# A change to a kernel

A Trainium2 kernel in raw Bass. Each change is traced through the code before it is run; then its result is given, and at the end why.

## The inputs

From the reference program:

~~~python
D_MODEL = 1024
BATCH = 1
SEQ = 512
DEPTH = 1
DEC_BATCH = 8
DEC_SEQ = 8
PAST_LEN = 1024
PAGE_SIZE = 128
H_NSA = 8
DK = 64
G_KV = 2
HPG = H_NSA // G_KV
KV_SLOTS = 4
CMP_STRIDE = 16
CMP_BLOCK = 2 * CMP_STRIDE
SLC_BLOCK = 64
N_SELECT = 16
WINDOW = 512
Q_BLOCK = 128
H_GLA = 4
DK_GLA = 64
DV_GLA = 128
GATE_RANK = 16
GATE_TAU = 16.0
GLA_CHUNK = 64
N_BUCKETS = 32
MAX_DISTANCE = 128
PEER_HEADS = 8
N_KEYS = 128
N_EXPERTS = N_KEYS * N_KEYS
PEER_QDIM = 256
PEER_TOPK = 16
PEER_BLOCK = 128
EPS = 1e-6
NEG = -1e30
FORCE = 1e4
IN_SIZES = (H_NSA * DK,) + (G_KV * DK,) * 6 + (3 * H_NSA, H_GLA * DK_GLA, H_GLA * DK_GLA, H_GLA * DV_GLA, GATE_RANK, H_GLA * DV_GLA)
D_IN = sum(IN_SIZES)
D_MIX = H_NSA * DK + H_GLA * DV_GLA
kernel_name = 'hybrid_nsa_gla_peer_step'
~~~

The reference program's inputs, by name, type and shape:

~~~text
x_prompt: float32 [1, 512, 1024]
x_sample: float32 [8, 8, 1024]
cache_kv: float32 [80, 128, 4, 2, 64]
cache_win: float32 [8, 512, 2, 2, 64]
state_gla: float32 [8, 4, 64, 128]
page_table: int32 [8, 8]
norm1_g: float32 [1024]
w_in: float32 [1024, 2856]
qn_g: float32 [64]
kn_cmp_g: float32 [64]
kn_slc_g: float32 [64]
kn_win_g: float32 [64]
cmp_w_pos: float32 [2, 2, 32]
cmp_proj: float32 [2, 2, 64, 64]
rel_bias: float32 [32, 8]
nsa_gate_b: float32 [24]
nsa_out_g: float32 [512]
gla_a_up: float32 [16, 256]
gla_a_b: float32 [256]
gla_out_g: float32 [128]
w_out: float32 [1024, 1024]
norm2_g: float32 [1024]
peer_wq: float32 [1024, 2048]
peer_qn_g: float32 [256]
peer_k1: float32 [8, 128, 128]
peer_k2: float32 [8, 128, 128]
peer_u: float32 [16384, 1024]
peer_v: float32 [16384, 1024]
~~~

## The kernel

This version passes the check below. Parts that the changes do not touch are left out, as marked.

~~~python
from contextlib import ExitStack
import numpy as np
import concourse.bass as bass
from concourse import mybir
ALU = mybir.AluOpType
ACT = mybir.ActivationFunctionType
F32 = mybir.dt.float32
F32R = mybir.dt.float32r
BF16 = mybir.dt.bfloat16
I32 = mybir.dt.int32
U32 = mybir.dt.uint32
X = mybir.AxisListType.X
P = 128
D = 1024
KD = D // P
SEQ = 512
DEC_B, DEC_T = 8, 8
NT = SEQ // P + 1
TOK = NT * P
# ... lines 20 to 22 left out
H, DK, G, HPG = 8, 64, 2, 4
# ... lines 24 to 26 left out
HG, DKG, DVG, RANK = 4, 64, 128, 16
TAU = 16.0
NB, MAXD = 32, 128
PH, NKEY, PQ, TOPK = 8, 128, 256, 16
# ... lines 31 to 36 left out
COL = {}
for _n, _s in SIZES.items():
    COL[_n] = sum(SIZES[m] for m in list(SIZES)[:list(SIZES).index(_n)])
# ... lines 40 to 45 left out
def part(S, name, lo=0, hi=NT):
# ... lines 47 to 49 left out
def sb(nc, ctx, name, shape, dt=F32):
    return ctx.enter_context(nc.sbuf_tensor(name, shape, dt))
def load_start(nc, S):
# ... lines 53 to 55 left out
    with nc.Block() as block:
        @block.sync
        def _(sp):
            n = 0
            for i, (_, src) in enumerate(rows):
                sp.dma_start(S.gains[:, i, :], src.partition_broadcast(P)).then_inc(s_in, 16)
            sp.dma_start(S.ident[:], S.c_ident[:, :]).then_inc(s_in, 16)
            sp.dma_start(S.iota[:], S.c_iota[:, :]).then_inc(s_in, 16)
            sp.dma_start(S.x[:, 0:4, :], S.x_prompt[0].rearrange("(t p) d -> p t d", p=P)).then_inc(s_in, 16)
            sp.wait_ge(s_zero, 1)
            sp.dma_start(S.x[0:64, 4, :], S.x_sample.rearrange("b t d -> (b t) d")).then_inc(s_in, 16)
            sp.wait_ge(s_in, 16 * (len(rows) + 4))
        @block.vector
        def _(dve):
            dve.memset(S.x[:, 4, :], 0.0).then_inc(s_zero, 1)
            dve.memset(S.ones[:], 1.0)
# ... lines 72 to 84 left out
            def _(sp):
                with nc.allow_non_contiguous_dma(reason="1024 gains, one per partition and chunk"):
                    sp.dma_start(gcol[:], gain.rearrange("(k p) -> p k", p=P)).then_inc(s_g, 16)
# ... lines 88 to 101 left out
            def _(dve):
                dve.wait_ge(s_sum, 1)
                dve.tensor_scalar(stat[:, 1, :], stat[:, 0, :], 1.0 / D, EPS, ALU.mult, ALU.add)
                dve.drain()
                dve.reciprocal(stat[:, 1, :], stat[:, 1, :]).then_inc(s_ms, 1)
                dve.wait_ge(s_rs, 1)
                for t in range(NT):
                    dve.tensor_scalar(xn[:, t, :], x[:, t, :], stat[:, 0, t:t + 1], None, ALU.mult).then_inc(s_xn, 1)
            @block.tensor
            def _(pe):
                pe.wait_ge(s_xn, NT)
                for k in range(KD):
                    if k >= 4:
                        pe.wait_ge(s_ev, k - 3)
                    for t in range(NT):
                        last = pe.transpose(S.ps2[:, k % 4, t * P:(t + 1) * P], xn[:, t, k * P:(k + 1) * P], S.ident[:])
                    last.then_inc(s_tr, 1)
def project_in(nc, S):
    with ExitStack() as ctx:
# ... lines 121 to 125 left out
            def _(sp):
                for k in range(KD):
                    sp.dma_start(w[:, k, :], S.w_in[k * P:(k + 1) * P, :]).then_inc(s_w, 16)
# ... lines 129 to 131 left out
        with nc.Block() as block:
            @block.tensor
            def _(pe):
                pe.wait_ge(s_w, 16 * KD)
                with pe.Fori(0, PCH) as c:
                    for t in range(NT):
                        pe.wait_ge(s_free, c * NT + t + 1)
                        for k in range(KD):
                            mm = pe.matmul(S.ps[:, t, 0:PCW], hT[:, k, t * P:(t + 1) * P],
                                           w[:, k, bass.ds(c * PCW, PCW)], start=(k == 0), stop=(k == KD - 1))
                        mm.then_inc(s_mm, 1)
            @block.vector
            def _(dve):
                dve.sem_inc(s_free, NT)
                with dve.Fori(0, PCH) as c:
                    for t in range(NT):
                        dve.wait_ge(s_mm, c * NT + t + 1)
                        dve.tensor_copy(S.pj[:, t, bass.ds(c * PCW, PCW)], S.ps[:, t, 0:PCW]).then_inc(s_free, 1)
def head_norms(nc, S):
    with ExitStack() as ctx:
# ... lines 152 to 154 left out
        gb = sb(nc, ctx, "gate_b", [P, 3 * H])
# ... lines 156 to 161 left out
        q, ks, kw = part(S, "q"), part(S, "ks"), part(S, "kw")
        with nc.Block() as block:
            @block.sync
            def _(sp):
                sp.dma_start(gb[:], S.nsa_gate_b.partition_broadcast(P)).then_inc(s_gb, 16)
# ... lines 167 to 179 left out
            def _(dve):
# ... lines 181 to 190 left out
                dve.tensor_tensor(S.gates[:], part(S, "gate"),
                                  gb[:].unsqueeze(1).to_broadcast([P, NT, 3 * H]), ALU.add).then_inc(s_zg, 1)
# ... lines 193 to 207 left out
            def _(act):
                act.wait_ge(s_inv, 1)
                act.activation(rs[:], ms[:], ACT.Sqrt).then_inc(s_rs, 1)
                act.wait_ge(s_zg, 1)
                act.activation(S.gate_hj[:].rearrange("p (h j) -> p j h", j=3),
                               S.gates[:, NT - 1, :].rearrange("p (j h) -> p j h", j=3), ACT.Sigmoid)
                act.drain()
                act.activation(S.gates[:], S.gates[:], ACT.Sigmoid)
def setup_buffers(nc, S, ctx):
    S.relb = sb(nc, ctx, "relb", [NB + 1, H])
    S.onehot = sb(nc, ctx, "bucket_onehot", [NB + 1, LVEC])
    S.wpos = sb(nc, ctx, "wpos", [P, 4, 2])
    S.msub = sb(nc, ctx, "msub", [P, NSUB])
    S.flips = sb(nc, ctx, "flips", [P, 2, P])
    S.s_bias_in = nc.alloc_semaphore("bias_inputs_loaded")
# ... lines 223 to 234 left out
def attention_setup(nc, S):
    with ExitStack() as ctx:
# ... lines 237 to 257 left out
        with nc.Block() as block:
            @block.sync
            def _(sp):
# ... lines 261 to 264 left out
                sp.dma_start(flipped[:], bass.AP(S.rv_t, DMAX - 384 - (P - 1), [[1, P], [LVEC, H], [1, 512]])).then_inc(s_t, 16)
# ... lines 266 to 298 left out
            def _(act):
                for i in (0, 2, 4):
                    act.wait_ge(s_tr, i + 1)
                    act.activation(targets[i], S.ps2[:, i % 2, 0:TOK], ACT.Copy).then_inc(s_ea, 1)
# ... lines 303 to 324 left out
def prompt_compress(nc, S):
    N, T = 31, 4
    with ExitStack() as ctx:
# ... lines 328 to 330 left out
        st = sb(nc, ctx, "pc_st", [N, 2, G])
# ... lines 332 to 337 left out
        with nc.Block() as block:
            @block.tensor
            def _(pe):
# ... lines 341 to 354 left out
                pe.transpose(S.ps[:, 3, 0:N], kc[:].rearrange("p g e -> p (g e)"), S.ident[0:N, 0:N]).then_inc(s_pe, 1)
            @block.vector
            def _(dve):
# ... lines 358 to 375 left out
                dve.tensor_tensor(kc[:], kc[:], S.gains[0:N, 3:4, :].to_broadcast([N, G, DK]), ALU.mult).then_inc(s_ve, 1)
# ... lines 377 to 379 left out
            def _(act):
                act.wait_ge(s_ve, 2)
                act.activation(st[:, 1, :], st[:, 0, :], ACT.Sqrt).then_inc(s_rt, 1)
def prompt_attention(nc, S):
# ... lines 384 to 386 left out
    with ExitStack() as ctx:
# ... lines 388 to 391 left out
        st = sb(nc, ctx, "pa_st", [P, 4, 4])
# ... lines 393 to 403 left out
        with nc.Block() as block:
# ... lines 405 to 447 left out
            def _(dve):
# ... lines 449 to 481 left out
                with dve.Fori(0, HPG) as j:
                    dve.tensor_copy(q[:], S.qT[:, bass.ds(j, 1), 0:SEQ].rearrange("p a n -> p (a n)")).then_inc(s_q, 1)
# ... lines 484 to 510 left out
def sample_attention(nc, S):
    NC, K1, KW = 63, PAST + DEC_T, WIN + DEC_T
    NSLC = 17
    with ExitStack() as ctx:
# ... lines 515 to 533 left out
        st = sb(nc, ctx, "sa_st", [P, 12])
# ... lines 535 to 553 left out
        with nc.Block() as block:
            @block.sync
            def _(sp):
                sp.dma_start(pt[:], S.page_table.rearrange("b n -> (b n)").unsqueeze(0)).then_inc(m["pages_loaded"], 16)
                sp.wait_ge(m["pages_loaded"], 16)
                with sp.Fori(0, 2) as rr:
                    for par in range(2):
                        s_ld = m["even_loaded"] if par == 0 else m["odd_loaded"]
                        sp.wait_ge(m["round_read"], rr * 2 + par + 1)
                        for bb in range(2):
                            b = rr * 4 + par * 2 + bb
                            for n in range(NPAGE):
                                page = sp.value_load(pt[0:1, bass.ds(b * NPAGE + n, 1)], min_val=0,
                                                     max_val=S.cache_kv.shape[0] - 1)
                                sp.dma_start(kv[:, par, bb, n, :],
                                             S.cache_kv[bass.ds(page, 1)].rearrange("a p s g d -> p (a s g d)")).then_inc(s_ld, 16)
                            sp.dma_start(wn[:, par, bb, :, :],
                                         S.cache_win[bass.ds(b, 1)].rearrange("a (n p) s g d -> p (a n) (s g d)", p=P)).then_inc(s_ld, 16)
                            sp.dma_start(vn[:, par, bb, 0, :],
                                         S.kv_sample[bass.ds(b, 1), :, 3].rearrange("a t g d -> t (a g d)")).then_inc(s_ld, 16)
                            sp.dma_start(vn[:, par, bb, 1, :],
                                         S.win_sample[bass.ds(b, 1), WIN - DEC_T:WIN, 1].rearrange("a t g d -> t (a g d)")).then_inc(s_ld, 16)
            @block.tensor
            def _(pe):
                with pe.Fori(0, 2) as rr:
                    for par in range(2):
# ... lines 580 to 628 left out
                        pe.transpose(S.ps[0:NC, 4, 256:384], lc[:], S.ident[:]).then_inc(m["cmp_turned"], 1)
# ... lines 630 to 662 left out
            def _(dve):
                dve.sem_inc(m["round_read"], 2)
                dve.memset(pext[:], 0.0)
                with dve.Fori(0, 2) as rr:
                    for par in range(2):
                        r1 = rr * 2 + par + 1
                        b0 = rr * 4 + par * 2
                        for bb in range(2):
                            at = (b0 + bb) * DEC_T + SEQ
                            dve.tensor_copy(q[:, bb], S.qT[:, :, bass.ds(at, DEC_T)])
                            dve.tensor_copy(kT[:, bb, PAST:K1], S.ksT[:, bass.ds(at, DEC_T)])
                            dve.tensor_copy(wT[:, bb, WIN:KW], S.kwT[:, bass.ds(at, DEC_T)])
# ... lines 675 to 696 left out
                        dve.tensor_tensor(kcv, kcv, kst[:, 1, :].unsqueeze(2).to_broadcast([NC, 4, DK]), ALU.mult)
                        dve.drain()
                        dve.tensor_tensor(kcv, kcv, S.gains[0:NC, 3:4, :].to_broadcast([NC, 4, DK]), ALU.mult).then_inc(m["kc_normed"], 1)
# ... lines 700 to 736 left out
                        dve.tensor_tensor(lsv, lsv, sel[:, 2, 0:16].unsqueeze(2).to_broadcast([P, 16, 64]), ALU.add)
# ... lines 738 to 751 left out
                        dve.tensor_tensor(st[:, 8:10], st[:, 8:10], S.grow[:, bass.ds(rr * 2 + par, 1), 1:3].rearrange("p a n -> p (a n)"), ALU.mult)
                        dve.wait_ge(m["values_ready"], r1)
                        dve.wait_ge(m["out_free"], r1)
                        dve.tensor_tensor(o[:], S.ps[:, 7, 0:DK], S.grow[:, bass.ds(rr * 2 + par, 1), 0:1].rearrange("p a n -> p (a n)").to_broadcast([P, DK]), ALU.mult)
# ... lines 756 to 760 left out
            def _(act):
                with act.Fori(0, 2) as rr:
                    for par in range(2):
# ... lines 764 to 772 left out
                        act.activation(lc[:], lc[:], ACT.Exp, bias=st[:, 0:1], accum_out=st[:, 1:2]).then_inc(m["cmp_exp"], 1)
                        act.wait_ge(m["logits_ready"], r1)
                        act.activation(ls[:], ls[:], ACT.Exp, bias=st[:, 6:7], accum_out=st[:, 7:8])
                        act.activation(lw[:], lw[:], ACT.Exp, bias=st[:, 4:5], accum_out=st[:, 5:6]).then_inc(m["exp_ready"], 1)
# ... lines 777 to 784 left out
            def _(pool):
                pool.sem_inc(m["out_free"], 1)
                with pool.Fori(0, 4) as r:
                    pool.wait_ge(m["out_ready"], r + 1)
                    for bb in range(2):
                        pool.dma_start(S.osa_dram[bass.ds(r * 2 + bb, 1)].rearrange("a t h d -> (a h) t d"),
# ... lines 791 to 797 left out
def gla_inputs(nc, S):
    with ExitStack() as ctx:
        aup = sb(nc, ctx, "gi_aup", [RANK, HG * DKG])
# ... lines 801 to 811 left out
        blocks = [(S.gq[:, p, :], COL["qg"] + p * P) for p in range(2)] + [(S.gk[:, p, :], COL["kg"] + p * P) for p in range(2)]
        with nc.Block() as block:
            @block.sync
            def _(sp):
                sp.dma_start(aup[:], S.gla_a_up[:, :]).then_inc(s_ld, 16)
                with nc.allow_non_contiguous_dma(reason="256 decay biases, one per partition"):
                    sp.dma_start(ab[:], S.gla_a_b.rearrange("(a p) -> p a", p=P)).then_inc(s_ld, 16)
                sp.dma_start(reset[:], S.c_reset.partition_broadcast(P)).then_inc(s_ld, 16)
                sp.dma_start(S.gmask[:], S.c_gmask.rearrange("a p n -> p a n")).then_inc(s_ld, 16)
                sp.dma_start(S.seqof[:], S.c_seqof[:, :]).then_inc(s_ld, 16)
                for p in range(2):
                    sp.dma_start(S.gs[:, p], S.state_gla.rearrange("b (a h) k v -> a (h k) b v", a=2)[p]).then_inc(s_ld, 16)
            @block.tensor
            def _(pe):
                for t in range(NT):
                    tr = pe.transpose(S.ps2[0:RANK, 0, t * P:(t + 1) * P],
                                      S.pj[:, t, COL["al"]:COL["al"] + RANK], S.ident[:])
                tr.then_inc(s_tr, 1)
                for i, (_, c) in enumerate(blocks):
                    if i >= 1:
                        pe.wait_ge(s_mv, i + 1)
                    for t in range(NT):
                        tr = pe.transpose(S.ps2[:, 1, t * P:(t + 1) * P], S.pj[:, t, c:c + P], S.ident[:])
# ... lines 835 to 838 left out
                    mm = pe.matmul(S.ps2[:, 2 + p, 512:TOK], aup[:, p * P:(p + 1) * P], alT[:, 512:TOK], start=True, stop=True)
                mm.then_inc(s_zm, 1)
            @block.vector
            def _(dve):
                dve.wait_ge(s_tr, 1)
                dve.tensor_copy(alT[:], S.ps2[0:RANK, 0, 0:TOK]).then_inc(s_mv, 1)
                for i, (dst, _) in enumerate(blocks):
                    dve.wait_ge(s_tr, i + 2)
                    dve.tensor_copy(dst, S.ps2[:, 1, 0:TOK]).then_inc(s_mv, 1)
                dve.wait_ge(s_zm, 1)
                for p in range(2):
                    dve.tensor_scalar(z[:, p, :], S.ps2[:, 2 + p, 0:TOK], ab[:, p:p + 1], None, ALU.add)
                dve.drain().then_inc(s_z, 1)
                dve.wait_ge(s_ln, 1)
                dve.scalar_tensor_tensor(z[:], z[:], 0.0, e[:], ALU.min, ALU.subtract)
                dve.drain()
                dve.tensor_scalar(z[:], z[:], 1.0 / TAU, None, ALU.mult)
                dve.drain()
                for p in range(2):
                    dve.tensor_tensor_scan(S.gb[:, p, :], reset[:], z[:, p, :], 0.0, ALU.mult, ALU.add)
            @block.scalar
            def _(act):
                act.wait_ge(s_z, 1)
                act.activation(e[:], z[:], ACT.Abs)
                act.drain()
                act.activation(e[:], e[:], ACT.Exp, scale=-1.0)
                act.drain()
# ... lines 866 to 891 stand in the diff
        s_sv = nc.alloc_semaphore("gc_state_ready")
        s_vb = nc.alloc_semaphore("gc_split_values_ready")
        s_kv = nc.alloc_semaphore("gc_sample_state_summed")
# ... lines 895 to 980 stand in the diff
                    for h in range(2):
                        hv = V + (2 * a + h) * DVG
                        dve.tensor_tensor(vb[:, h], S.pj[:, CH, hv:hv + DVG].unsqueeze(1).to_broadcast([P, DEC_B, DVG]),
                                          S.seqof[:].unsqueeze(2).to_broadcast([P, DEC_B, DVG]), ALU.mult)
# ... lines 985 to 1025 stand in the diff
                    for h in range(2):
                        for w in range(2):
                            mm = pe.matmul(out[64 * h:64 * h + 64, w * 512:(w + 1) * 512], keT[:, a, 64 * h:64 * h + 64],
                                           vb[:, h, 4 * w:4 * w + 4, :].rearrange("p b v -> p (b v)"), start=True, stop=True)
                    mm.then_inc(s_kv, 1)
            @block.sync
            def _(sp):
                sp.wait_ge(s_sv, CH)
                sp.dma_start(S.gla_prompt[0].rearrange("(a h) k v -> (h k) a v", a=2), st[:]).then_inc(s_out, 16)
                sp.wait_ge(s_new, 1)
                for a in range(2):
                    sp.dma_start(S.gla_sample.rearrange("b (a h) k v -> a (h k) b v", a=2)[a], S.gs[:, a]).then_inc(s_out, 16)
                sp.wait_ge(s_out, 48)
                sp.wait_ge(S.s_kv_out, 16 * (4 + DEC_B))
def gla_finish(nc, S):
    with ExitStack() as ctx:
        sq = sb(nc, ctx, "gf_sq", [P, NT, HG * DVG])
        gain = sb(nc, ctx, "gf_gain", [P, DVG])
        st = sb(nc, ctx, "gf_st", [P, 2, NT, HG])
        s_ld = nc.alloc_semaphore("gf_loaded")
        s_inv = nc.alloc_semaphore("gf_inverse_ready")
        s_rt = nc.alloc_semaphore("gf_root_ready")
        o4 = S.ogla.rearrange("p t (h v) -> p t h v", h=HG)
        q4 = sq[:].rearrange("p t (h v) -> p t h v", h=HG)
        with nc.Block() as block:
            @block.sync
            def _(sp):
                sp.dma_start(gain[:], S.gla_out_g.partition_broadcast(P)).then_inc(s_ld, 16)
            @block.vector
            def _(dve):
                dve.tensor_tensor(sq[:], S.ogla, S.ogla, ALU.mult)
# ... lines 1057 to 1059 left out
                dve.tensor_scalar(st[:, 0], st[:, 0], 1.0 / DVG, EPS, ALU.mult, ALU.add)
# ... lines 1061 to 1063 left out
                dve.tensor_tensor(o4, o4, st[:, 1].unsqueeze(3).to_broadcast([P, NT, HG, DVG]), ALU.mult)
                dve.drain()
                dve.wait_ge(s_ld, 16)
                dve.tensor_tensor(o4, o4, gain[:].unsqueeze(1).unsqueeze(1).to_broadcast([P, NT, HG, DVG]), ALU.mult)
                dve.wait_ge(s_rt, 2)
                dve.drain()
                dve.tensor_tensor(S.ogla, S.ogla, sq[:], ALU.mult)
            @block.scalar
            def _(act):
                act.wait_ge(s_inv, 1)
                act.activation(st[:, 1], st[:, 0], ACT.Sqrt).then_inc(s_rt, 1)
                act.activation(sq[:], part(S, "rg"), ACT.Silu).then_inc(s_rt, 1)
def mix_out(nc, S):
    with ExitStack() as ctx:
# ... lines 1078 to 1080 left out
        st = sb(nc, ctx, "mo_st", [P, 2, NT])
# ... lines 1082 to 1093 left out
        with nc.Block() as block:
            @block.sync
            def _(sp):
                with nc.allow_non_contiguous_dma(reason="512 gains, one per partition and chunk"):
                    sp.dma_start(gcol[:, 0:4], S.nsa_out_g.rearrange("(k p) -> p k", p=P)).then_inc(s_g, 16)
                sp.dma_start(S.x1[:, 0:4, :], S.x_prompt[0].rearrange("(t p) d -> p t d", p=P)).then_inc(s_w, 16)
                for k in range(KD):
                    sp.dma_start(w[:, k, :], S.w_out[k * P:(k + 1) * P, :]).then_inc(s_w, 16)
                sp.wait_ge(s_z, 1)
                sp.dma_start(S.x1[0:64, 4, :], S.x_sample.rearrange("b t d -> (b t) d")).then_inc(s_w, 16)
# ... lines 1104 to 1117 left out
            def _(dve):
# ... lines 1119 to 1129 left out
                with dve.Fori(0, 2) as c:
                    for t in range(NT):
                        dve.wait_ge(s_mm, c * NT + t + 1)
                        x = S.x1[:, t, bass.ds(c * 512, 512)]
                        dve.tensor_tensor(x, S.ps[:, t, :], x, ALU.add).then_inc(s_free, 1)
            @block.tensor
            def _(pe):
                pe.wait_ge(s_xn, 1)
                for k in range(KD):
                    if k >= 4:
                        pe.wait_ge(s_ev, k - 3)
                    for t in range(NT):
                        tr = pe.transpose(S.ps2[:, k % 4, t * P:(t + 1) * P], S.mix[:, t, k * P:(k + 1) * P], S.ident[:])
# ... lines 1143 to 1145 left out
                with pe.Fori(0, 2) as c:
                    for t in range(NT):
                        pe.wait_ge(s_free, c * NT + t + 1)
                        for k in range(KD):
                            mm = pe.matmul(S.ps[:, t, :], mixT[:, k, t * P:(t + 1) * P], w[:, k, bass.ds(c * 512, 512)],
                                           start=(k == 0), stop=(k == KD - 1))
                        mm.then_inc(s_mm, 1)
ROWS = [P] * (NT - 1) + [DEC_B * DEC_T]
GONE = -3e38
def peer_select(nc, S):
    HALF = PQ // 2
    with ExitStack() as ctx:
# ... lines 1158 to 1186 left out
        s_sv = nc.alloc_semaphore("ps_scores_moved")
        score = S.ps[:, 4:7, :].rearrange("p a (b n) -> p (a b) n", b=2)
        with nc.Block() as block:
            @block.sync
            def _(sp):
                with nc.allow_non_contiguous_dma(reason="256 gains, one per partition and half"):
                    sp.dma_start(gcol[:], S.peer_qn_g.rearrange("(a p) -> p a", p=P)).then_inc(s_g, 16)
                with sp.Fori(0, PH // 2) as i:
                    for par in range(2):
                        h = i * 2 + par
                        sp.wait_ge(s_sv, h + 1)
                        sp.dma_start(wq[:, par], S.peer_wq[:, bass.ds(h * PQ, PQ)].rearrange("(k p) n -> p k n", p=P)).then_inc(s_ld[par], 16)
                        sp.dma_start(kk[:, par, 0], S.peer_k1[bass.ds(h, 1)].rearrange("a k d -> (a k) d")).then_inc(s_ld[par], 16)
                        sp.dma_start(kk[:, par, 1], S.peer_k2[bass.ds(h, 1)].rearrange("a k d -> (a k) d")).then_inc(s_ld[par], 16)
            @block.tensor
            def _(pe):
                with pe.Fori(0, PH // 2) as i:
                    for par in range(2):
                        n = i * 2 + par + 1
                        pe.wait_ge(s_ld[par], (i + 1) * 48)
                        for a in range(2):
                            for lo, hi in ((0, SEQ), (SEQ, NTOK)):
# ... lines 1209 to 1211 left out
                        for a in range(2):
                            tr = pe.transpose(S.ps[:, 1, (a + 2) * P:(a + 3) * P], kk[:, par, a], S.ident[:])
                        tr.then_inc(s_q, 1)
                        pe.wait_ge(s_sv, n + 1)
# ... lines 1216 to 1229 left out
            def _(act):
                act.wait_ge(s_g, 16)
                with act.Fori(0, PH) as h:
                    act.wait_ge(s_q, h + 1)
                    act.activation(sq[:], S.ps2[:, 0:2, 0:NTOK], ACT.Square).then_inc(s_sq, 1)
                    for a in range(2):
                        act.activation(qg[:, a, :], S.ps2[:, a, 0:NTOK], ACT.Copy, scale=gcol[:, a:a + 1])
                    act.drain().then_inc(s_qg, 1)
                    act.activation(kT[:], S.ps[:, 1, 256:512].rearrange("p (a n) -> p a n", a=2), ACT.Copy).then_inc(s_ke, 1)
                    act.wait_ge(s_iv, h + 1)
                    act.activation(rs[:, 1, :], rs[:, 0, :], ACT.Sqrt).then_inc(s_rt, 1)
            @block.vector
            def _(dve):
# ... lines 1243 to 1247 left out
                dve.sem_inc(s_sv, 2)
# ... lines 1249 to 1256 left out
                def head(h, more):
# ... lines 1258 to 1262 left out
                    dve.drain().then_inc(s_sv, 1)
# ... lines 1264 to 1307 left out
def peer_gates(nc, S):
    with ExitStack() as ctx:
        s1 = sb(nc, ctx, "pg_sum", [P, NT * PH])
        s_df = nc.alloc_semaphore("pg_shifted")
        s_ex = nc.alloc_semaphore("pg_exp_ready")
# ... lines 1313 to 1317 left out
        with nc.Block() as block:
            @block.vector
            def _(dve):
                dve.tensor_tensor(S.gate16[:], b3, b3[:, :, 0:1].to_broadcast([P, NT * PH, TOPK]), ALU.subtract).then_inc(s_df, 1)
                dve.wait_ge(s_ex, 1)
                dve.tensor_reduce(s1[:], S.gate16[:], X, ALU.add)
                dve.drain()
                dve.reciprocal(s1[:], s1[:])
                dve.drain()
                dve.tensor_tensor(b3, S.gate16[:], s1[:].unsqueeze(2).to_broadcast([P, NT * PH, TOPK]), ALU.mult).then_inc(s_gt, 1)
                for i in range(3):
                    dve.wait_ge(s_tr, i + 1)
                    dve.tensor_copy(S.selT[:, i, :], S.ps2[:, i, 0:NTOK]).then_inc(s_ev, 1)
            @block.scalar
            def _(act):
                act.wait_ge(s_df, 1)
                act.activation(S.gate16[:], S.gate16[:], ACT.Exp).then_inc(s_ex, 1)
            @block.tensor
            def _(pe):
                pe.wait_ge(s_gt, 1)
                for i, src in enumerate(srcs):
                    for t in range(NT):
                        tr = pe.transpose(S.ps2[:, i, t * P:(t + 1) * P], src[:, t].rearrange("p h k -> p (h k)"), S.ident[:])
                    tr.then_inc(s_tr, 1)
NBLK = 64
BLOCKS = NTOK // NBLK
def peer_gate_matrix(nc, S):
    STEP = 8
    ITS = NBLK // (2 * STEP)
    with ExitStack() as ctx:
# ... lines 1348 to 1355 left out
        with nc.Block() as block:
            @block.vector
            def _(dve):
                dve.sem_inc(s_mm, 4)
                with dve.Fori(0, NTOK // (2 * STEP)) as i:
                    for par in range(2):
                        m = i * 2 + par
                        dve.wait_ge(s_mm, m * 2 + 2)
                        dve.tensor_tensor(o1[:, par], S.selT[:, 0, bass.ds(m * STEP, STEP)].unsqueeze(2).to_broadcast([P, STEP, NKEY]),
                                          S.iota[:].unsqueeze(1).to_broadcast([P, STEP, NKEY]), ALU.is_equal).then_inc(s_o1, 1)
                        for j in range(STEP):
                            n = m * STEP + j
                            dve.tensor_scalar(o2[:, par, j], S.iota[:], S.selT[:, 1, bass.ds(n, 1)],
                                              S.selT[:, 2, bass.ds(n, 1)], ALU.is_equal, ALU.mult).then_inc(s_o2, 1)
# ... lines 1370 to 1383 left out
            def _(act):
                act.sem_inc(s_ev, 4)
                with act.Fori(0, BLOCKS // 3) as b:
                    for part in range(3):
                        act.wait_ge(s_st[part], b * 16 + 16)
                        with act.Fori(0, ITS) as i:
                            for q in range(4):
                                act.wait_ge(s_mm, (b * 3 + part) * 4 * ITS + i * 4 + q + 5)
                                act.activation(gt[:, part, :, bass.ds(i * 2 * STEP + q * 4, 4)],
                                               S.ps[:, q, :].rearrange("p (j n) -> p n j", j=4), ACT.Copy).then_inc(s_ev, 1)
            @block.sync
            def _(sp):
                for part in range(3):
                    sp.sem_inc(s_st[part], 16)
                with sp.Fori(0, BLOCKS // 3) as b:
                    for part in range(3):
                        sp.wait_ge(s_ev, (b * 3 + part) * 4 * ITS + 4 * ITS + 4)
                        sp.dma_start(S.gm_dram[bass.ds(b * 3 + part, 1)].rearrange("a p i n -> p (a i n)"),
                                     gt[:, part].rearrange("p i n -> p (i n)")).then_inc(s_st[part], 16)
                for part in range(3):
                    sp.wait_ge(s_st[part], 16 * (BLOCKS // 3 + 1))
def peer_experts(nc, S):
    GS = 2
    NG = NKEY // GS
    HALF = NTOK // 2
    PASSES = [(0, 0), (0, 1), (1, 0)]
    with ExitStack() as ctx:
# ... lines 1411 to 1417 left out
        vs = sb(nc, ctx, "pe_v_parts", [P, 2, 2, GS, D], F32R)
# ... lines 1419 to 1442 left out
        with nc.Block() as block:
            @block.sync
            def _(sp):
                def load(gr, par):
                    sp.dma_start(u[:, par], u_v[:, bass.ds(gr * GS, GS), :]).then_inc(s_u[par], 16)
                    sp.dma_start(g[:, par].rearrange("p b s n -> p b (s n)"),
                                 S.gm_dram[:, :, bass.ds(gr * GS, GS), :].rearrange("b p s n -> p b (s n)")).then_inc(s_u[par], 16)
                    sp.dma_start(v[:, par], v_v[:, bass.ds(gr * GS, GS), :]).then_inc(s_v[par], 16)
# ... lines 1451 to 1460 left out
                sp.wait_ge(s_ya, NG * NU + 4)
# ... lines 1462 to 1465 left out
            def _(pe):
# ... lines 1467 to 1515 left out
                pe.wait_ge(s_w, NG * GS)
                pe.wait_ge(s_vl, NG * GS)
                output(NG - 1, 1, range(NU))
            @block.scalar
            def _(act):
# ... lines 1521 to 1525 left out
                def group(gr, par, fills, free, last=False):
                    for s in range(GS):
# ... lines 1528 to 1539 left out
                        act.activation(vs[:, par, 0, s, :], v[:, par, s, :], ACT.Copy).then_inc(s_vh, 1)
# ... lines 1541 to 1549 left out
            def _(pool):
                def group(gr, par):
                    for s in range(GS):
                        pool.wait_ge(s_vh, gr * GS + s + 1)
                        pool.tensor_tensor(vs[:, par, 1, s, :], v[:, par, s, :], vs[:, par, 0, s, :].bitcast(F32), ALU.subtract).then_inc(s_vl, 1)
                with pool.Fori(0, NG // 2) as it:
                    group(it * 2, 0)
                    group(it * 2 + 1, 1)
            @block.vector
            def _(dve):
                def low(n, slot):
                    for half in range(2):
                        dve.wait_ge(s_uh, n * 2 + half + 1)
                        dve.tensor_tensor(uT[:, slot, 1, half * 4:half * 4 + 4, :].rearrange("p k n -> p (k n)"), S.ps[:, half, :],
                                          uT[:, slot, 0, half * 4:half * 4 + 4, :].rearrange("p k n -> p (k n)").bitcast(F32),
                                          ALU.subtract).then_inc(s_ul, 1)
# ... lines 1566 to 1593 left out
                dve.tensor_tensor(hs[:, 1], S.h2T[:, :, 0:NTOK], hs[:, 0].bitcast(F32), ALU.subtract).then_inc(s_hl, 1)
# ... lines 1595 to 1601 left out
def constants():
# ... lines 1603 to 1618 left out
    at = np.arange(TOK)
    reset = np.where(at < SEQ, at % P, at % DEC_T) > 0
    causal = tok[:, None] <= tok[None]
    gmask = np.stack([causal, causal & (tok[:, None] // DEC_T == tok[None] // DEC_T)])
# ... lines 1623 to 1641 left out
        S.ident = sb(nc, ctx, "ident", [P, P])
        S.ones = sb(nc, ctx, "ones", [P, 1])
        S.gains = sb(nc, ctx, "gains", [P, 4, DK])
        S.gates = sb(nc, ctx, "gates", [P, NT, 3 * H])
        S.ps = ctx.enter_context(nc.psum_tensor("ps", [P, 8, 512], F32))
        S.ps2 = S.ps[:].rearrange("p (a b) n -> p a (b n)", b=2)
        S.iota = sb(nc, ctx, "iota", [P, NKEY])
        S.mix = sb(nc, ctx, "mix", [P, NT, D])
        S.onsa, S.ogla = S.mix[:, :, 0:H * DK], S.mix[:, :, H * DK:D]
        S.x = S.mix
        with ExitStack() as c0:
            token_mixers(nc, S, c0)
        S.x1 = sb(nc, ctx, "x1", [P, NT, D])
        mix_out(nc, S)
        S.h2T = sb(nc, ctx, "h2T", [P, KD, TOK])
# ... lines 1657 to 1668 left out
    S.pj = sb(nc, ctx, "pj", [P, NT, D_IN])
# ... lines 1670 to 1672 left out
        S.qT = sb(nc, c2, "qT", [P, 4, TOK])
        S.ksT = sb(nc, c2, "ksT", [P, TOK])
        S.kwT = sb(nc, c2, "kwT", [P, TOK])
        S.cproj = sb(nc, c2, "cproj", [P, 2, DK])
        S.grp = sb(nc, c2, "grp", [P, P])
        S.misc = sb(nc, c2, "misc", [P, 40])
        S.w16 = sb(nc, c2, "w16", [P, 4, 2, NSUB])
        S.sbias = sb(nc, c2, "sbias", [P, PAST + DEC_T])
        S.grow = sb(nc, c2, "grow", [P, 4, 3])
# ... lines 1682 to 1695 left out
        S.gq = sb(nc, c2, "gq", [P, 2, TOK])
        S.gk = sb(nc, c2, "gk", [P, 2, TOK])
        S.gb = sb(nc, c2, "gb", [P, 2, TOK])
        S.gs = sb(nc, c2, "gs", [P, 2, DEC_B, DVG])
        S.gmask = sb(nc, c2, "gmask", [P, 2, P])
        S.seqof = sb(nc, c2, "seqof", [P, DEC_B])
# ... lines 1702 to 1713 left out
    S = Shared()
# ... lines 1715 to 1717 left out
     S.peer_u, S.peer_v) = (dram[n] for n in INPUTS)
    (S.c_reset, S.c_gmask, S.c_seqof, S.c_flips, S.c_ident, S.c_bucket, S.c_sub, S.c_group, S.c_misc, S.c_iota) = (dram[n] for n in CONSTANTS)
    (S.y_prompt, S.y_sample, S.kv_prompt, S.kv_sample, S.win_prompt, S.win_sample, S.gla_prompt, S.gla_sample) = (nc.dram_tensor("out_" + n, shape, F32, kind="ExternalOutput").ap() for n, shape in OUTPUTS)
    (S.rv_t, S.gate_t, S.gm_t, S.osa_t) = (nc.dram_tensor(n, shape, F32, kind="Internal") for n, shape in SCRATCH)
    S.rv_dram = S.rv_t.ap()
    S.gate_dram = S.gate_t.ap()
    S.gm_dram = S.gm_t.ap()
    S.osa_dram = S.osa_t.ap()
# ... lines 1726 to 1728 left out
~~~

## The check

Each version is built for the chip and then run in the instruction-level simulator with its race detector on. The run must end, and the outputs must be finite and agree with the reference within bounds. A version can fail by a data race, a semaphore race, a deadlock, NaN or inf, wrong values, a read of memory that it has not written, or a refusal by the build. The simulator fills memory that was never written with NaN and refuses most reads of bytes that still belong to an earlier tile.

## Change 1, to the kernel above

~~~diff
--- before.py
+++ after.py
@@ -866,26 +866,25 @@
                 act.activation(e[:], e[:], ACT.Ln, bias=S.ones[:, 0:1]).then_inc(s_ln, 1)
 def gla_chunks(nc, S):
     GRP, NG, CLAMP, QS = 8, P // 8, 40.0, DKG ** -0.5
+    CH = SEQ // P
+    V = COL["vg"]
     with ExitStack() as ctx:
-        bs = sb(nc, ctx, "gc_b", [P, 2, P])
-        qs = sb(nc, ctx, "gc_q", [P, 2, P])
-        ks = sb(nc, ctx, "gc_k", [P, 2, P])
         dq = sb(nc, ctx, "gc_dq", [P, 2, P])
         de = sb(nc, ctx, "gc_de", [P, 2, P])
-        eb = sb(nc, ctx, "gc_eb", [P, 2, P])
-        qt = sb(nc, ctx, "gc_qt", [P, 2, NG, 2, GRP])
-        qe = sb(nc, ctx, "gc_qe", [P, 2, P])
-        ke = sb(nc, ctx, "gc_ke", [P, 2, P])
+        eb = sb(nc, ctx, "gc_eb", [P, 2, 2, P])
+        qt = sb(nc, ctx, "gc_qt", [P, 2, 2, NG, 2, GRP])
+        qe = sb(nc, ctx, "gc_qe", [P, 2, 2, P])
+        ke = sb(nc, ctx, "gc_ke", [P, 2, 2, P])
+        kt = sb(nc, ctx, "gc_kt", [P, 2, 2, NG, P])
         keT = sb(nc, ctx, "gc_keT", [P, 2, P])
-        kt = sb(nc, ctx, "gc_kt", [P, 2, NG, P])
         at = sb(nc, ctx, "gc_at", [P, HG, P])
-        vs = sb(nc, ctx, "gc_v", [P, HG * DVG])
         st = sb(nc, ctx, "gc_state", [P, 2, DVG])
         qb = sb(nc, ctx, "gc_qb", [P, 2, DEC_B, P])
         vb = sb(nc, ctx, "gc_vb", [P, 2, DEC_B, DVG])
         s_df = nc.alloc_semaphore("gc_exponents_ready")
         s_ex = nc.alloc_semaphore("gc_exps_ready")
         s_fa = nc.alloc_semaphore("gc_factors_ready")
+        s_fb = nc.alloc_semaphore("gc_second_pair_keys_ready")
         s_at = nc.alloc_semaphore("gc_attention_summed")
         s_am = nc.alloc_semaphore("gc_attention_masked")
         s_o = nc.alloc_semaphore("gc_outputs_summed")
@@ -895,86 +894,65 @@
         s_new = nc.alloc_semaphore("gc_sample_state_ready")
         s_out = nc.alloc_semaphore("gc_states_stored")
         attn = S.ps[:, 0:2, 0:2 * P].rearrange("p a (n h e) -> p a n h e", h=2, e=GRP)
-        CH = SEQ // P
-        V = COL["vg"]
-        def factors_dve(dve, c, n, sample):
-            dve.tensor_copy(bs[:], S.gb[:, :, c])
-            dve.tensor_copy(qs[:], S.gq[:, :, c])
-            dve.tensor_copy(ks[:], S.gk[:, :, c])
-            dve.drain()
-            groups = bs[:].rearrange("p a (n e) -> p (a n) e", e=GRP)
-            ref = groups[:, :, 3:4]
-            dve.tensor_tensor(dq[:].rearrange("p a (n e) -> p (a n) e", e=GRP), groups,
-                              ref.to_broadcast([P, 2 * NG, GRP]), ALU.subtract)
-            for a in range(2):
-                dve.tensor_tensor(kt[:, a], bs[:, a, 3::GRP].unsqueeze(2).to_broadcast([P, NG, P]),
-                                  bs[:, a:a + 1, :].to_broadcast([P, NG, P]), ALU.subtract)
-            if sample:
-                dve.tensor_tensor(de[:].rearrange("p a (n e) -> p (a n) e", e=GRP),
-                                  groups[:, :, GRP - 1:GRP].to_broadcast([P, 2 * NG, GRP]), groups, ALU.subtract)
-            else:
-                dve.tensor_tensor(de[:], bs[:, :, P - 1:P].to_broadcast([P, 2, P]), bs[:], ALU.subtract)
-            dve.drain()
-            dve.tensor_scalar(dq[:], dq[:], CLAMP, None, ALU.min)
-            dve.tensor_scalar(kt[:], kt[:], CLAMP, None, ALU.min)
-            dve.drain().then_inc(s_df, 1)
-            dve.wait_ge(s_ex, n)
-            for h in range(2):
-                r = slice(64 * h, 64 * h + 64)
-                for a in range(2):
-                    dve.scalar_tensor_tensor(qt[r, a, :, h, :], qs[r, a, :].rearrange("p (n e) -> p n e", e=GRP), QS,
-                                             dq[r, a, :].rearrange("p (n e) -> p n e", e=GRP), ALU.mult, ALU.mult)
-            dve.scalar_tensor_tensor(qe[:], qs[:], QS, eb[:], ALU.mult, ALU.mult)
-            dve.tensor_tensor(ke[:], ks[:], de[:], ALU.mult)
-            for a in range(2):
-                dve.tensor_tensor(kt[:, a], kt[:, a], ks[:, a:a + 1, :].to_broadcast([P, NG, P]), ALU.mult)
-            if sample:
-                dve.drain()
-                for a in range(2):
-                    for b in range(DEC_B):
-                        dve.tensor_copy(qb[:, a, b, b * GRP:(b + 1) * GRP], qe[:, a, b * GRP:(b + 1) * GRP])
-            dve.drain().then_inc(s_fa, 1)
-            dve.wait_ge(s_at, n)
-            for h in range(HG):
-                dve.tensor_tensor(at[:, h, :].rearrange("p (n e) -> p n e", e=GRP), attn[:, h // 2, :, h % 2, :],
-                                  S.gmask[:, int(sample)].rearrange("p (n e) -> p n e", e=GRP), ALU.mult)
-            dve.tensor_copy(keT[:], S.ps[:, 4, 0:256].rearrange("p (a n) -> p a n", a=2))
-            dve.drain().then_inc(s_am, 1)
-        def exps_act(act, n):
-            act.wait_ge(s_df, n)
-            act.activation(dq[:], dq[:], ACT.Exp)
-            act.activation(de[:], de[:], ACT.Exp)
-            act.activation(eb[:], bs[:], ACT.Exp)
-            act.activation(kt[:], kt[:], ACT.Exp)
-            act.drain().then_inc(s_ex, 1)
-        def attention_pe(pe, n):
-            pe.wait_ge(s_fa, n)
-            for a in range(2):
-                for i in range(NG):
-                    mm = pe.matmul(attn[:, a, i, :, :].rearrange("p h e -> p (h e)"), kt[:, a, i, :],
-                                   qt[:, a, i, :, :].rearrange("p h e -> p (h e)"), start=True, stop=True)
-            for a in range(2):
-                mm = pe.transpose(S.ps[:, 4, a * P:(a + 1) * P], ke[:, a, :], S.ident[:])
-            mm.then_inc(s_at, 1)
+        outs = S.ps[:, 2, :]
+        span = [slice(c * P, (c + 1) * P) for c in range(CH + 1)]
+        groups = lambda x: x.rearrange("p a (n e) -> p a n e", e=GRP)
         with nc.Block() as block:
             @block.vector
             def _(dve):
+                def factors(c):
+                    p = c % 2
+                    b = S.gb[:, :, span[c]]
+                    b4 = groups(b)
+                    dve.tensor_tensor(groups(dq[:]), b4, b4[:, :, :, 3:4].to_broadcast([P, 2, NG, GRP]), ALU.subtract)
+                    for a in range(2):
+                        dve.tensor_tensor(kt[:, p, a], b[:, a, 3::GRP].unsqueeze(2).to_broadcast([P, NG, P]),
+                                          b[:, a:a + 1, :].to_broadcast([P, NG, P]), ALU.subtract)
+                    if c == CH:
+                        dve.tensor_tensor(groups(de[:]), b4[:, :, :, GRP - 1:GRP].to_broadcast([P, 2, NG, GRP]), b4, ALU.subtract)
+                    else:
+                        dve.tensor_tensor(de[:], b[:, :, P - 1:P].to_broadcast([P, 2, P]), b, ALU.subtract)
+                    dve.drain()
+                    dve.tensor_scalar(dq[:], dq[:], CLAMP, None, ALU.min)
+                    dve.tensor_scalar(kt[:, p], kt[:, p], CLAMP, None, ALU.min)
+                    dve.drain().then_inc(s_df, 1)
+                    dve.wait_ge(s_ex, c + 1)
+                    for h in range(2):
+                        r = slice(64 * h, 64 * h + 64)
+                        for a in range(2):
+                            dve.scalar_tensor_tensor(qt[r, p, a, :, h, :], S.gq[r, a, span[c]].rearrange("p (n e) -> p n e", e=GRP), QS,
+                                                     dq[r, a, :].rearrange("p (n e) -> p n e", e=GRP), ALU.mult, ALU.mult)
+                    dve.scalar_tensor_tensor(qe[:, p], S.gq[:, :, span[c]], QS, eb[:, p], ALU.mult, ALU.mult)
+                    dve.tensor_tensor(ke[:, p], S.gk[:, :, span[c]], de[:], ALU.mult)
+                    dve.tensor_tensor(kt[:, p, 0], kt[:, p, 0], S.gk[:, 0:1, span[c]].to_broadcast([P, NG, P]), ALU.mult)
+                    if c == CH:
+                        dve.drain()
+                        for a in range(2):
+                            for b in range(DEC_B):
+                                dve.tensor_copy(qb[:, a, b, b * GRP:(b + 1) * GRP], qe[:, p, a, b * GRP:(b + 1) * GRP])
+                    dve.drain().then_inc(s_fa, 1)
+                def mask(c):
+                    dve.wait_ge(s_at, c + 1)
+                    for h in range(HG):
+                        dve.tensor_tensor(at[:, h, :].rearrange("p (n e) -> p n e", e=GRP), attn[:, h // 2, :, h % 2, :],
+                                          S.gmask[:, int(c == CH)].rearrange("p (n e) -> p n e", e=GRP), ALU.mult)
+                    dve.tensor_copy(keT[:], S.ps[:, 4, 0:256].rearrange("p (a n) -> p a n", a=2))
+                    dve.drain().then_inc(s_am, 1)
+                    dve.wait_ge(s_o, c + 1)
+                    dve.tensor_copy(S.ogla[:, c, :], outs)
                 dve.memset(st[:], 0.0)
                 dve.memset(qb[:], 0.0)
                 dve.memset(qt[:], 0.0)
                 dve.drain()
-                with dve.Fori(0, CH) as c:
-                    dve.tensor_copy(vs[:], S.pj[:, bass.ds(c, 1), V:V + HG * DVG].rearrange("p t v -> p (t v)"))
-                    factors_dve(dve, bass.ds(c * P, P), c + 1, False)
-                    dve.wait_ge(s_o, c + 1)
-                    dve.tensor_copy(S.ogla[:, bass.ds(c, 1), :].rearrange("p t (h v) -> p (t h) v", h=HG), S.ps[:, 0:4, 2 * P:3 * P])
+                factors(0)
+                for c in range(CH):
+                    factors(c + 1)
+                    mask(c)
                     for a in range(2):
-                        dve.scalar_tensor_tensor(st[:, a, :], st[:, a, :], eb[:, a, P - 1:P], S.ps[:, 5 + a, 0:DVG],
+                        dve.scalar_tensor_tensor(st[:, a, :], st[:, a, :], eb[:, c % 2, a, P - 1:P], S.ps[:, 5 + a, 0:DVG],
                                                  ALU.mult, ALU.add)
                     dve.drain().then_inc(s_sv, 1)
-                factors_dve(dve, slice(SEQ, SEQ + P), CH + 1, True)
-                dve.wait_ge(s_o, CH + 1)
-                dve.tensor_copy(S.ogla[:, CH, :].rearrange("p (h v) -> p h v", h=HG), S.ps[:, 0:4, 2 * P:3 * P])
+                mask(CH)
                 for a in range(2):
                     if a:
                         dve.wait_ge(s_kv, a)
@@ -985,41 +963,57 @@
                     dve.drain().then_inc(s_vb, 1)
                 for a in range(2):
                     dve.tensor_tensor(S.gs[:, a], S.gs[:, a],
-                                      eb[:, a, GRP - 1:64:GRP].unsqueeze(2).to_broadcast([P, DEC_B, DVG]), ALU.mult)
+                                      eb[:, CH % 2, a, GRP - 1:64:GRP].unsqueeze(2).to_broadcast([P, DEC_B, DVG]), ALU.mult)
                 dve.drain()
                 dve.wait_ge(s_kv, 2)
                 for a in range(2):
                     g2 = S.gs[:, a].rearrange("p b v -> p (b v)")
                     dve.tensor_tensor(g2, g2, S.ps2[:, a, :] if a == 0 else S.ps2[:, 3, :], ALU.add)
                 dve.drain().then_inc(s_new, 1)
+            @block.gpsimd
+            def _(pool):
+                for c in range(CH + 1):
+                    pool.wait_ge(s_ex, c + 1)
+                    pool.tensor_tensor(kt[:, c % 2, 1], kt[:, c % 2, 1], S.gk[:, 1:2, span[c]].to_broadcast([P, NG, P]), ALU.mult)
+                    pool.drain().then_inc(s_fb, 1)
             @block.scalar
             def _(act):
-                with act.Fori(0, CH) as c:
-                    exps_act(act, c + 1)
-                exps_act(act, CH + 1)
+                for c in range(CH + 1):
+                    act.wait_ge(s_df, c + 1)
+                    act.activation(dq[:], dq[:], ACT.Exp)
+                    act.activation(de[:], de[:], ACT.Exp)
+                    act.activation(eb[:, c % 2], S.gb[:, :, span[c]], ACT.Exp)
+                    act.activation(kt[:, c % 2], kt[:, c % 2], ACT.Exp)
+                    act.drain().then_inc(s_ex, 1)
             @block.tensor
             def _(pe):
-                with pe.Fori(0, CH) as c:
-                    attention_pe(pe, c + 1)
+                for c in range(CH + 1):
+                    p = c % 2
+                    pe.wait_ge(s_fa, c + 1)
+                    for a in range(2):
+                        if a:
+                            pe.wait_ge(s_fb, c + 1)
+                        for i in range(NG):
+                            pe.matmul(attn[:, a, i, :, :].rearrange("p h e -> p (h e)"), kt[:, p, a, i, :],
+                                      qt[:, p, a, i, :, :].rearrange("p h e -> p (h e)"), start=True, stop=True)
+                    for a in range(2):
+                        mm = pe.transpose(S.ps[:, 4, a * P:(a + 1) * P], ke[:, p, a, :], S.ident[:])
+                    mm.then_inc(s_at, 1)
                     pe.wait_ge(s_am, c + 1)
+                    if c > 0:
+                        pe.wait_ge(s_sv, min(c, CH))
                     for h in range(HG):
                         a, r = h // 2, slice(64 * (h % 2), 64 * (h % 2) + 64)
-                        v = vs[:, h * DVG:(h + 1) * DVG]
-                        pe.matmul(S.ps[:, h, 2 * P:3 * P], at[:, h, :], v, start=True, stop=False)
-                        pe.matmul(S.ps[r, 5 + a, 0:DVG], keT[:, a, r], v, start=True, stop=True)
-                    for h in range(HG):
-                        a, r = h // 2, slice(64 * (h % 2), 64 * (h % 2) + 64)
-                        mm = pe.matmul(S.ps[:, h, 2 * P:3 * P], qe[r, a, :], st[r, a, :], start=False, stop=True)
-                    mm.then_inc(s_o, 1)
-                    pe.wait_ge(s_sv, c + 1)
-                attention_pe(pe, CH + 1)
-                pe.wait_ge(s_am, CH + 1)
-                for h in range(HG):
-                    a, r = h // 2, slice(64 * (h % 2), 64 * (h % 2) + 64)
-                    pe.matmul(S.ps[:, h, 2 * P:3 * P], at[:, h, :], S.pj[:, CH, V + h * DVG:V + (h + 1) * DVG], start=True, stop=False)
-                    for b in range(DEC_B):
-                        mm = pe.matmul(S.ps[:, h, 2 * P:3 * P], qb[r, a, b, :], S.gs[r, a, b, :], start=False, stop=(b == DEC_B - 1))
-                mm.then_inc(s_o, 1)
+                        v = S.pj[:, c, V + h * DVG:V + (h + 1) * DVG]
+                        out = outs[:, h * DVG:(h + 1) * DVG]
+                        pe.matmul(out, at[:, h, :], v, start=True, stop=False)
+                        if c < CH:
+                            mm = pe.matmul(out, qe[r, p, a, :], st[r, a, :], start=False, stop=True)
+                            pe.matmul(S.ps[r, 5 + a, 0:DVG], keT[:, a, r], v, start=True, stop=True)
+                        else:
+                            for b in range(DEC_B):
+                                mm = pe.matmul(out, qb[r, a, b, :], S.gs[r, a, b, :], start=False, stop=(b == DEC_B - 1))
+                    pe.drain().then_inc(s_o, 1)
                 for a in range(2):
                     pe.wait_ge(s_vb, a + 1)
                     out = S.ps2[:, 0, :] if a == 0 else S.ps2[:, 3, :]
~~~

### Trace

1. Hunks in order.
 - H1: `CH`, `V` move up. `bs`, `qs`, `ks`, `vs` go. `eb`, `qt`, `qe`, `ke`, `kt` gain a parity dimension of 2. Semaphore `s_fb` is new.
 - H2: `factors_dve`, `exps_act`, `attention_pe` go. `outs` is PSUM bank 2; `span` and `groups` are helpers. `factors(c)` and `mask(c)` are closures, with `factors(c + 1)` issued before `mask(c)`. The state update reads `eb[:, c % 2, ...]`.
 - H3: the sample decay reads `eb[:, CH % 2, ...]`. A gpsimd body multiplies `kt[:, c % 2, 1]`. ACT and PE loops are unrolled over 5 trips; PE waits on `s_fb`, `s_sv`, and signals `s_o` by a drain.

2. Space. Removed: 3 x 1024 + 2048 = 5120 bytes. Added: eb 1024, qt 2048, qe 1024, ke 1024, kt 16384 = 21504. Growth is 16384. The buffers of `gla_chunks` come to 65536. Visible live tensors: pj 57120, mix 20480, gq/gk/gb 15360, gs 8192, masks 1056, constants about 2.5 KiB. The sum is near 170 KB against about 213 KB usable. Some buffers in left-out lines cannot be added, but the margin is about 42 KB.

3. Shapes. `b4` is [128, 2, 16, 8] with strides 640, 8, 1: three free dimensions, as in `o4`'s `tensor_tensor`, which also cannot merge its broadcast dimensions. `b[:, a, 3::GRP]` has 16 elements. `kt[:, p]` is contiguous. `eb[:, 0, a, 7:64:8]` is [128, 8]. The loop variable `b` in `factors` shadows the AP only after its last use. These are legal.

4. Gpsimd operands: `kt[:, c % 2, 1]` is [128, 16, 128] in SBUF, and `S.gk[:, 1:2, span[c]]` broadcasts to that shape, also SBUF. No PSUM is involved. Each core works on its own partitions, so nothing crosses cores. DVE multiplies only `kt[:, p, 0]`, disjoint bytes.

5. Trip 0. DVE clears `st`, `qb`, `qt` and drains. `factors(0)`: s_df = 1, ACT writes dq, de, eb[0], kt[0], s_ex = 1, DVE finishes and s_fa = 1. Then `factors(1)` brings s_df, s_ex, s_fa to 2 before `mask(0)`. Does this reuse of single-buffered `dq` and `de` hit a reader? Their last readers are DVE's qt and ke multiplications, followed by `dve.drain().then_inc(s_fa, 1)`, and ACT wrote them before s_ex = 1.

6. Is the unused half of `qt` zero in both parities? `dve.memset(qt[:], 0.0)` covers both slots, and the writes touch only `r` with its own `h`. The zeros persist.

7. Middle trip: `factors(2)` writes kt[0] while pool or PE may still hold trip 0's kt[0]. DVE has passed `dve.wait_ge(s_at, c + 1)` with value 1 in `mask(0)`. PE raises s_at to 1 after its matmuls, and issued those for a = 1 after `pe.wait_ge(s_fb, c + 1)`, which follows pool's drain. The chain pool, PE, DVE therefore precedes the write. `qt[0]` and `ke[0]` have the same cover by s_at. The Trainium skill's TensorE page says matmuls complete in program order, so the increment on the last transpose covers the earlier attention matmuls.

8. `qe[0]` is read later, by the output matmul. `mask(0)` also waits s_o >= 1, raised by `pe.drain()` after all of trip 0's matmuls. `factors(2)` comes after that wait. `eb[0]` is rewritten by ACT only after s_df = 3, raised after trip 0's state update and `dve.drain().then_inc(s_sv, 1)`. That update reads slot 0 while `factors(1)` filled slot 1, so the decay is the right chunk's.

9. `at` and `keT` are single. `mask(c)` rewrites them after s_o >= c from the previous mask. The drain before s_o covers the `keT` matmul issued after the last `mm`, which an increment on `mm` would have missed.

10. Can PE overwrite banks 0, 1 or 4 while DVE reads them? After outputs of c, PE enters c+1 with s_fa already c+2. It had waited s_am >= c+1, which is raised after the reads of `attn` and of bank 4 drain. Concurrent DVE reads are then in banks 2, 5 and 6. PE writes those only after s_am >= c+2, after DVE's copy of `outs` and the state update in program order with drains. No shared bank is in flight.

11. Bank 2 now holds four heads. A start=True write clears the bits of the whole bank. For head 0: `start=True, stop=False` into columns 0:128, then the accumulating `qe` matmul at once; only then does head 1 start. Each earlier group is finished when its bits are cleared, and data stays. At c = 4 the eight `qb` matmuls also follow directly. The `keT` matmul between heads goes to banks 5 and 6, with the two heads in different quadrants.

12. Row tiles in bank 2: head 0's `qe` uses rows 0 to 63 and head 1's rows 64 to 127. Between them stands head 1's `at` matmul with K = 128, over all rows. Two half-row writes are never neighbours into this bank. Over a full-array matmul beside a half-row one the Trainium skill gives no separate rule; it reports the collision for different row tiles of one tiling mode, which these adjacent pairs are not.

13. State ordering: at c = 1 PE waits `s_sv` >= 1, at c = 3 >= 3, at c = 4 >= min(4, 4) = 4. s_sv reaches exactly 4. DVE updates `st` only after s_o = c+1, so PE has read the older state. Trip 0 uses the zeroed `st`, ordered by s_am.

14. Values: `vs` is replaced by `S.pj[:, c, V + ...]`, the same columns, written in an earlier block. `outs` is [128, 512] in head order, matching `S.ogla[:, c, :]`. Factors read `S.gb`, `S.gq`, `S.gk` directly and nobody writes them here.

15. Tail: `mask(4)` waits s_o = 5, then vb, gs and eb[0] are used. eb[0] was last written by trip 4, since 4 % 2 = 0. The sample product for a = 0 writes banks 0 and 1 after s_vb = 1, after the masked reads; a = 1 uses banks 6 and 7 after s_vb = 2, after the last state update.

16. Cycles: DVE in `factors(c+1)` needs only ACT; PE in trip c needs factors, pool and mask. Pool needs s_ex only. ACT cannot reach trip c+2 before s_at = c+1, and each counter comes from one engine in order. No loop of waits forms.

17. Weighing: every rotation by two is closed. The riskiest new access is pool's in-place product on `kt[:, c % 2, 1]` against its later rewrite, closed by `pe.wait_ge(s_fb, c + 1)` followed by DVE's wait on s_at. Next is the shared bank 2, closed by issuing each head's accumulation before the next start. The version is expected to pass.

Verdict before the run: it passes the check (chance of passing: 88 in 100).

### Result

The version failed with a data race.

~~~text
PsumBankConflict: PSUM bank conflict (core 0): PE WRITE(ps) and the earlier PE WRITE(ps) both use PSUM bank 2, partitions 0-31, and nothing orders them: the earlier instruction is PE instruction #1698 and engine PE is only synchronized with PE instructions through #1696. PSUM collision: two Tensor Engine matmuls from different row tiles (stationary operands at SBUF partitions 0 and 64, tiling mode 64x128) write the same PSUM bank quadrant (partitions 0-127 and 0-127) without ordering. The PE array runs different row tiles of one tiling mode concurrently; on trn2 this is NRT error 1004 (PSUM_COLLISION) at 4 or more fp32 columns per matmul and silently wrong sums at 1-2 columns.
Prior Instruction I-3884 :  PE Matmult out=[dt.float32@ps_set+1024:[[4096, 128], [1, 128]]] in=[dt.float32@gc_state_set:[[256, 64], [1, 128]], dt.float32@gc_qe_set:[[512, 64], [1, 128]]] start_tensor_calc=False stop_tensor_calc=True tile_size=(64, 128) tile_position=(0, 0) 
Current Instruction I-3887 :  PE Matmult out=[dt.float32@ps_set+1152:[[4096, 128], [1, 128]]] in=[dt.float32@gc_state_set+16384:[[256, 64], [1, 128]], dt.float32@gc_qe_set+32768:[[512, 64], [1, 128]]] start_tensor_calc=False stop_tensor_calc=True tile_size=(64, 128) tile_position=(64, 0) 
~~~

## Trying a fix

The message sets PE #1698, `qe[r, p, a, :]` times `st` from SBUF partition 0, against the same product from partition 64. Both write bank 2, at float offsets 1024 and 1152: heads 0 and 1. PE is known complete only through #1696. `outs = S.ps[:, 2, :]` set this off; formerly each head had its own bank. The queue runs at, qe, keT and at between the two row tiles, but the full-height matmuls supply no completion wait. Heads 2 and 3, and the sample's `qb[r, a, b, :]` products, repeat the slip. A repair can order the row tiles or part their banks. Bank 3 is unused here, so even heads take bank 2 and odd heads bank 3, without waits inside the head loop; the copy restores head order.

~~~diff
--- before.py
+++ after.py
@@ -895,5 +895,5 @@
         s_out = nc.alloc_semaphore("gc_states_stored")
         attn = S.ps[:, 0:2, 0:2 * P].rearrange("p a (n h e) -> p a n h e", h=2, e=GRP)
-        outs = S.ps[:, 2, :]
+        outs = S.ps[:, 2:4, 0:2 * DVG]
         span = [slice(c * P, (c + 1) * P) for c in range(CH + 1)]
         groups = lambda x: x.rearrange("p a (n e) -> p a n e", e=GRP)
@@ -940,5 +940,6 @@
                     dve.drain().then_inc(s_am, 1)
                     dve.wait_ge(s_o, c + 1)
-                    dve.tensor_copy(S.ogla[:, c, :], outs)
+                    dve.tensor_copy(S.ogla[:, c, :].rearrange("p (a w v) -> p w a v", w=2, v=DVG),
+                                    outs.rearrange("p w (a v) -> p w a v", a=2))
                 dve.memset(st[:], 0.0)
                 dve.memset(qb[:], 0.0)
@@ -1006,5 +1007,5 @@
                         a, r = h // 2, slice(64 * (h % 2), 64 * (h % 2) + 64)
                         v = S.pj[:, c, V + h * DVG:V + (h + 1) * DVG]
-                        out = outs[:, h * DVG:(h + 1) * DVG]
+                        out = outs[:, h % 2, a * DVG:(a + 1) * DVG]
                         pe.matmul(out, at[:, h, :], v, start=True, stop=False)
                         if c < CH:
~~~

Every half-height product in bank 2 now starts at row 0, and every one in bank 3 at row 64, in prompt and sample trips. Each bank finishes one head before the next `start=True`. The new risk is the permuted copy: source bank w, half a must land at head 2a + w, which both four-dimensional views give. Bank 3 has the same s_o and s_am cover as bank 2. A hidden second fault is the remaining doubt. Chance of passing: 88 in 100.

The patched version passed the check.

The run passed, so the checker no longer finds the conflict; the patched version was not run on a chip. The patch cures the fault: row tiles 0 and 64 no longer share an output bank, and no wait is added. It gives up the single-bank output and its plain copy. One phrase is wrong: "at, qe, keT and at between the two row tiles" lists four matmuls, but only head 0's `keT` and head 1's `at` stand between the two `qe` products.

## Why change 1 failed

The deciding rule is in the message and in the Trainium skill's PSUM page: different row tiles may not write one bank at the same time, and software must order them. Matmuls start and complete in program order, but their writes can still overlap. Before the change `S.ps[:, h, 2 * P:3 * P]` kept the heads apart. The page measures the error at four or more columns; whether a full-array matmul in between prevents it on a chip was not run.

The trace in hindsight. Step 12 found the right pair of row tiles and then dismissed it: "Two half-row writes are never neighbours into this bank." For c < CH the statement is true; at c = 4 each head's eight `qb` matmuls are half-row neighbours in this bank, though all from one row tile. The step assumed without a rule that a K = 128 matmul in between keeps row tiles apart. It then tested the "one tiling mode" wording on the adjacent full-array and half-row pairs, instead of on the two `qe` matmuls, which share one mode. A search of the head loop for a wait, or a comparison with the removed lines, would have shown the gap.

Step 11's reasoning on cleared bits holds for numbers, but the program order of groups says nothing about overlap between row tiles. Step 17 named bank 2 as a risk and closed it with that same issue order. The growth in step 2 and the semaphore counts in steps 5 and 13 recount correctly.

To carry over. When a change packs several matmul outputs into one PSUM bank and the same 32-partition quadrant, list the stationary operand's start partition of every writer and require a real wait or an explicit drain between different row tiles of one tiling mode, whatever matmuls are issued between them; otherwise give each row tile its own bank.
